# A change to a kernel

A Trainium2 kernel in raw Bass. Each change is traced through the code before it is run; then its result is given, and at the end why.

## The inputs

From the reference program:

~~~python
D_MODEL = 1024
BATCH = 1
SEQ = 128
DEPTH = 1
DEC_BATCH = 1
DEC_SEQ = 1024
PAST_LEN = 128
GRID_W = 64
GLA_HEADS = 4
GLA_KEY = D_MODEL // 2
GLA_VAL = D_MODEL
GLA_DK = GLA_KEY // GLA_HEADS
GLA_DV = GLA_VAL // GLA_HEADS
GATE_RANK = 16
GLA_TAU = 16.0
GLA_CHUNK = 64
S5_WIDTH = D_MODEL
S5_GROUP = 16
S5_GROUPS = S5_WIDTH // S5_GROUP
S5_STATE = 64
S5_CHUNK = 128
LRU_WIDTH = 3 * D_MODEL // 2
LRU_BLOCK = 128
LRU_BLOCKS = LRU_WIDTH // LRU_BLOCK
LRU_CONV = 4
LRU_C = 8.0
MLP_HIDDEN = 4 * D_MODEL
ALPHA = (2.0 * DEPTH) ** 0.25
BETA = (8.0 * DEPTH) ** -0.25
IN_WIDTHS = (GLA_KEY, GLA_KEY, GLA_VAL, GLA_VAL, 2 * GATE_RANK, S5_WIDTH, LRU_WIDTH, LRU_WIDTH, 3 * D_MODEL)
IN_COLS = sum(IN_WIDTHS)
kernel_name = "hybrid_gla_s5_rglru_flow_step"
F32 = jnp.float32
~~~

The reference program's inputs, by name, type and shape:

~~~text
x_prompt: float32 [1, 128, 1024]
x_sample: float32 [1, 1024, 1024]
state_gla: float32 [1, 1, 2, 4, 128, 256]
state_s5_re: float32 [1, 1, 2, 64, 64]
state_s5_im: float32 [1, 1, 2, 64, 64]
state_lru: float32 [1, 1, 2, 1536]
c: float32 [1, 1024]
c_ctx: float32 [1024]
w_ada: float32 [1, 1024, 6144]
b_ada: float32 [1, 6144]
w_in: float32 [1, 1024, 10272]
gla_w_gate: float32 [1, 2, 16, 512]
gla_b_gate: float32 [1, 2, 512]
gla_norm_g: float32 [1, 1024]
s5_lam_re: float32 [1, 2, 64, 64]
s5_lam_im: float32 [1, 2, 64, 64]
s5_log_step: float32 [1, 2, 64]
s5_b_re: float32 [1, 64, 64, 16]
s5_b_im: float32 [1, 64, 64, 16]
s5_c_re: float32 [1, 64, 16, 64]
s5_c_im: float32 [1, 64, 16, 64]
s5_d: float32 [1, 1024]
s5_w_glu: float32 [1, 1024, 1024]
lru_conv_w: float32 [1, 4, 1536]
lru_conv_b: float32 [1, 1536]
lru_w_a: float32 [1, 2, 12, 128, 128]
lru_b_a: float32 [1, 2, 1536]
lru_w_i: float32 [1, 2, 12, 128, 128]
lru_b_i: float32 [1, 2, 1536]
lru_lam: float32 [1, 2, 1536]
w_br_gla: float32 [1, 1024, 1024]
w_br_s5: float32 [1, 1024, 1024]
w_br_lru: float32 [1, 1536, 1024]
w_out: float32 [1, 1024, 1024]
ln1_g: float32 [1, 1024]
ln1_b: float32 [1, 1024]
ln2_g: float32 [1, 1024]
ln2_b: float32 [1, 1024]
w_mlp_in: float32 [1, 1024, 4096]
w_mlp_out: float32 [1, 4096, 1024]
~~~

## The kernel

This version passes the check below. Parts that the changes do not touch are left out, as marked.

~~~python
from contextlib import ExitStack
import numpy as np
import concourse.bass as bass
from concourse import mybir
F32 = mybir.dt.float32
F32R = mybir.dt.float32r
I32 = mybir.dt.int32
ALU = mybir.AluOpType
ACT = mybir.ActivationFunctionType
P = 128
D = 1024
KD = D // P
TC = 128
TS = 1024
T = TC + TS
NB = 3
BW = T // NB
# ... lines 18 to 21 left out
HEADS = 4
DK = 128
DV = 256
RANK = 16
# ... lines 26 to 28 left out
LBLK = 12
# ... lines 30 to 39 left out
GROUPS = 64
S5P = 64
S5I = 16
SCH = 8
NCH = T // SCH
# ... lines 45 to 49 left out
UW = 1024
PROJ0 = 7
AHEAD = 3
AHEAD_BANK = (0, 1, 5, 6, 7, 2, 3, 4, 0)
GATE_BANK = (0, 1, 5)
AHEAD_UNITS = 5
U_AHEAD = 3
U_BANK = (0, 1, 2)
PAD_SLACK = 32
(PC_W, PC_B, PC_BA, PC_BI, PC_C, PC_H0, PC_NEG, PC_NEG2) = (0, 4, 5, 7, 9, 11, 13, 15)
NPC = 17
class Chain:
    def __init__(self, eng, sem, i=0, per=0):
        self.eng, self.sem, self.base, self.per, self.n = eng, sem, i * per, per, 0
# ... lines 64 to 81 left out
class Early:
    COLS = 4 * T + HEADS * DK + 4 * HEADS + NPAIR + T // 2 + 2 * UW
# ... lines 84 to 91 stand in the diff
        self.run = sb("run", [P, T], mybir.dt.bfloat16)
        self.hi, self.lo = sb("gla_hi", [P, UW], F32R), sb("gla_lo", [P, UW], F32R)
class Merge:
    LEAD = 2
    def __init__(self, core, ctx):
        def sb(name, shape, dt=F32):
            return ctx.enter_context(core.nc.sbuf_tensor(name, shape, dt))
        self.nc = core.nc
        self.raw, self.hi, self.lo = core.raw[::-1], core.hi[::-1], core.lo[::-1]
        self.x1 = sb("x1", [P, KD, T])
        self.y = sb("mrg_y", [P, LBLK, 2, T], F32R)
        self.cols = KD * T + 2 * LBLK * T
        self.yb = None
    def alloc_sems(self):
# ... lines 106 to 116 stand in the diff
        self.nc, self.ctx, self.dram = nc, ctx, dram
        self.zero = ctx.enter_context(nc.sbuf_tensor("zero", [P, 1], F32))[:, 0:1]
        self.psum = ctx.enter_context(nc.psum_tensor("bank", [P, 8 * 512], F32))
        self.bank = [self.psum[:, i * 512:(i + 1) * 512] for i in range(8)]
        self.stage, self.sems = 1, []
    def weight_buffers(self, ctx):
        self.raw, self.hi, self.lo = ([ctx.enter_context(self.nc.sbuf_tensor(f"w{self.stage}_{part}{s}", [P, UW], dt)) for s in range(2)]
                                      for part, dt in (("raw", F32), ("hi", F32R), ("lo", F32R)))
    def sem(self, name):
        self.sems.append(self.nc.alloc_semaphore(name=f"stage{self.stage}_{name}"))
        return self.sems[-1]
    def end_stage(self):
        self.nc.clear_and_free_semaphores(self.sems)
        self.nc.all_engine_barrier()
        self.stage, self.sems = self.stage + 1, []
def low_parts(pool, lo, raw, hi):
    for x in range(0, UW, UW // 4):
        part = slice(x, x + UW // 4)
        ins = pool.tensor_tensor(lo[:, part], raw[:, part], hi[:, part].bitcast(F32), ALU.subtract)
# ... lines 136 to 138 left out
        self.core = core
        self.raw, self.hi, self.lo = [r[:] for r in core.raw], core.hi, core.lo
        self.raw_in = [core.sem(f"{name}_raw_in{s}") for s in range(2)]
        self.hi_done = core.sem(f"{name}_hi_done")
        self.split_done = core.sem(f"{name}_split_done")
# ... lines 144 to 150 left out
    def load(self, sync, u, par, src, width=UW):
# ... lines 152 to 170 left out
    def split_lo(self, pool, u, par):
        pool.wait_ge(self.hi_done, u + 1)
        low_parts(pool, self.lo[par], self.raw[par], self.hi[par]).then_inc(self.split_done, 1)
# ... lines 174 to 190 left out
def modulate_and_lru(core, hhi, hlo, mod, lctx, gctx):
    nc, dram = core.nc, core.dram
    with ExitStack() as ctx:
        ctx.callback(core.end_stage)
        def sb(name, shape, dt=F32):
            return ctx.enter_context(nc.sbuf_tensor(name, shape, dt))
        def sem(name):
            return core.sem(name)
        NSR, NSC = 4, 5
        S = Stream(core, "lru")
        with ExitStack() as early:
            def tmp_sb(name, shape):
                return early.enter_context(nc.sbuf_tensor(name, shape, F32))
# ... lines 204 to 213 left out
        pre = Early(nc, gctx)
# ... lines 215 to 231 left out
        params = sb("lru_params", [P, LBLK, NPC])
# ... lines 233 to 240 left out
        (params_in, lw_in, lw_hi_done, lw_done, zero_done, z_done, c_done, dve_s, act_s, x_mm, x_free, y_mm,
         y_free, g_mm, g_free, conv_done, xh_done, xl_done, tanh_done, s_done, f_done, b_done, dir_done, y_done,
         y_out, fin_out) = (
            sem(n) for n in (
                "params_in", "lw_in", "lw_hi_done", "lw_done", "zero_done", "z_done", "c_done", "dve_s", "act_s",
                "x_mm", "x_free", "y_mm", "y_free", "g_mm", "g_free", "conv_done", "xh_done", "xl_done",
                "tanh_done", "s_done", "f_done", "b_done", "dir_done", "y_done", "y_out", "fin_out"))
# ... lines 248 to 252 left out
        x_in = [sem(f"x_in{k}") for k in range(KD)]
# ... lines 254 to 259 stand in the diff
        with nc.Block() as block:
            @block.sync
            def _(sync):
                sync.sem_inc(S.split_done, 2)
                def source(u):
                    return dram["lru_units"][u] if u < NEXT else dram["gla_units"][u - NEXT]
# ... lines 266 to 276 left out
                def load_row(m):
                    if m >= NSR:
                        sync.wait_ge(row_used, 2 * (m - NSR + 1))
                    sync.dma_start(wrow[m % NSR][:], dram["w_ada_rows"][m]).then_inc(wrow_in[m % NSR], 16)
# ... lines 281 to 316 left out
                sync.dma_start(params[:, :, 0:PC_NEG], dram["lru_params"]).then_inc(params_in, 16)
# ... lines 318 to 322 left out
                for i in range(LBLK):
                    if i:
                        store_y(i - 1)
                    load_y(i + 2)
# ... lines 327 to 333 stand in the diff
                sync.wait_ge(fin_out, 16)
                sync.wait_ge(y_out, 16 * LBLK)
                sync.wait_ge(S.split_done, 2 + NEXT + AHEAD_UNITS)
# ... lines 337 to 340 left out
            def _(pool):
                def gates_lo(i):
                    pool.wait_ge(lw_hi_done, i + 1)
                    pool.tensor_tensor(lw_lo[:], lw_raw[:], lw_hi[:].bitcast(F32), ALU.subtract).then_inc(lw_done, 1)
                pool.memset(core.zero, 0.0).then_inc(zero_done, 1)
                pool.memset(tiny[:], 1e-30).then_inc(zero_done, 1)
                S.split_lo(pool, 0, 0)
                S.split_lo(pool, 1, 1)
                gates_lo(0)
# ... lines 350 to 358 stand in the diff
                low_parts(pool, S.lo[1], S.raw[0], S.hi[1]).then_inc(S.split_done, 1)
            @block.tensor
            def _(pe):
                def band(u, b, out):
                    cols = slice(b * BW, (b + 1) * BW)
                    if b == 0:
                        pe.wait_ge(S.split_done, u + 3)
                    for k in range(KD):
                        w = slice(k * P, (k + 1) * P)
                        for n, (wts, r) in enumerate(((S.hi, hhi), (S.hi, hlo), (S.lo, hhi))):
                            mm = pe.matmul(out, wts[u % 2][:, w], r[:, k, cols],
# ... lines 370 to 384 left out
                def gates(i, first, count):
# ... lines 386 to 388 left out
                    for g in range(first, first + count):
                        n = GN * i + g
                        w = slice((g // NB) * P, (g // NB + 1) * P)
                        cols = slice(g % NB * BW, (g % NB + 1) * BW)
# ... lines 393 to 399 left out
                for m in range(NCOL):
                    pe.wait_ge(wcol_in[m % NSC], 16 * (m // NSC + 1))
                    for k in range(KD):
                        mm = pe.matmul(core.bank[7][:, 2 * m:2 * m + 2], wcol[m % NSC][:, k * P:(k + 1) * P],
                                       csilu[:, k, :], start=(k == 0), stop=(k == KD - 1))
                    mm.then_inc(col_used, 1)
# ... lines 406 to 408 left out
                for i in range(LBLK):
                    for b in range(NB):
                        if i + 1 < LBLK:
                            x_band(i + 1, b)
                        gates(i, 4 * b, 4)
# ... lines 414 to 417 left out
                for n in range(AHEAD * NB):
                    if n == 2:
# ... lines 420 to 429 stand in the diff
                    band(NEXT + n // NB, n % NB, core.bank[AHEAD_BANK[n]][:, 0:BW]).then_inc(gla_mm, 1)
            @block.scalar
            def _(act):
                def unit_hi(u):
                    if u == NEXT + 2:
                        act.wait_ge(gla_mm, NB)
                    if u <= NEXT + 2:
# ... lines 437 to 520 left out
                for i in range(LBLK):
# ... lines 522 to 528 left out
                            evac_y(i)
                            act.activation(warm[:], tiny[:], ACT.Sigmoid)
# ... lines 531 to 536 stand in the diff
                    if i + 1 < LBLK:
                        high_part(i + 1)
                    roots(i)
# ... lines 540 to 551 stand in the diff
                                   bias=pre.params[:, 0, 0:1]).then_inc(gate_free, 1)
                act.wait_ge(gate_free, NB)
                act.activation(pre.ki[:], pre.qd[:], ACT.Abs).then_inc(gla_a, 1)
                act.wait_ge(gla_a, 1)
                act.activation(pre.ki[:], pre.ki[:], ACT.Exp, scale=-1.0).then_inc(gla_a, 1)
                act.wait_ge(gla_a, 2)
                act.activation(pre.ki[:], pre.ki[:], ACT.Ln, bias=1.0).then_inc(ln_done, 1)
                act.wait_ge(S.raw_in[1], 16 * (LBLK + 2))
                act.activation(pre.hi[:], S.raw[1], ACT.Copy).then_inc(S.hi_done, 1)
                for b in range(NB):
                    act.wait_ge(gla_mm, NB + b + 1)
                    act.activation(pre.q[:, b * BW:(b + 1) * BW], core.bank[AHEAD_BANK[NB + b]][:, 0:BW], ACT.Copy,
                                   scale=DK ** -0.5).then_inc(q_done, 1)
                act.wait_ge(S.raw_in[0], 16 * (LBLK + 3))
                act.activation(S.hi[1][:], S.raw[0], ACT.Copy).then_inc(S.hi_done, 1)
            @block.vector
            def _(dve):
# ... lines 569 to 633 left out
                def modulation():
# ... lines 635 to 654 left out
                    for n in range(NB * KD + 1):
# ... lines 656 to 665 left out
                        if n:
                            b, k = divmod(n - 1, KD)
                            cols = slice(b * BW, (b + 1) * BW)
# ... lines 669 to 679 left out
                for i in range(LBLK):
# ... lines 681 to 685 left out
                    if i + 1 < LBLK:
# ... lines 687 to 692 stand in the diff
                dve.scalar_tensor_tensor(pre.qd[:], pre.qd[:], 0.0, pre.ki[:], ALU.min, ALU.subtract).then_inc(forgot, 1)
                dve.wait_ge(forgot, 1)
                st(dve.tensor_tensor_scan(pre.ki[:], pre.run[:], pre.qd[:], 0.0, ALU.mult, ALU.add))
                half = pre.ki[:].rearrange("p (n x) -> p n x", x=P)[:, :, 0:GCH]
                st(dve.tensor_copy(pre.mids[:], half[:, :, GCH - 1]))
                dve.tensor_tensor(half, half, pre.mids[:].unsqueeze(2).to_broadcast([P, NPAIR, GCH]),
                                  ALU.subtract).then_inc(cum_done, 1)
        return pre, s5_lam
def gla(core, hhi, hlo, pre, lam):
    nc, dram = core.nc, core.dram
    with ExitStack() as ctx:
        ctx.callback(core.end_stage)
        def sb(name, shape, dt=F32):
            return ctx.enter_context(nc.sbuf_tensor(name, shape, dt))
        def sem(name):
            return core.sem(name)
# ... lines 709 to 715 stand in the diff
        mids = [pre.mids, sb("mids1", [P, NPAIR])]
# ... lines 717 to 721 left out
        kt = [sb(f"kt{d}", [P, NPAIR, DK]) for d in range(2)]
# ... lines 723 to 736 left out
        (small_in, state_in, band_mm, band_free, item_mm, free_act, free_dve, act_s, dve_s, ln_done, cum_done, ec_done, ke_done,
         k_free, gated, sc_mm, st_done, o_mm, o_done, sq_done, vs_done, rs_done, gm_done, rm_done, final_done, const_done) = (
            sem(n) for n in (
                "small_in", "state_in", "band_mm", "band_free", "item_mm", "free_act", "free_dve", "act_s", "dve_s", "ln_done",
# ... lines 741 to 746 stand in the diff
        STEPS = [(0, n) for n in range(NPAIR)] + [(1, 0)] + [(1, n) for n in range(NPAIR - 1, 0, -1)]
        PIECES = ((0, 1, 2), (0, 2, 1))
        LAST = HEADS - 1
# ... lines 750 to 754 left out
        UNITS = [("glr", 0, 0), ("q", 0, 0), ("k", 0, 0), ("v", 0, 0), ("v", 0, 1)]
        SLOT = [0, 1, 0, 2, 1]
# ... lines 757 to 859 left out
        with nc.Block() as block:
            @block.sync
            def _(sync):
# ... lines 863 to 875 left out
                def load_cached(h):
                    if h:
                        sync.wait_ge(st_done, NSTEP * (h - 1) + NPAIR + 1)
                    for d in range(2):
                        sync.dma_start(cached[d][:], dram["state_gla"][HEADS * d + h]).then_inc(state_in, 16)
                def store_final(h, d):
                    sync.wait_ge(final_done, 2 * h + d + 1)
                    sync.dma_start(dram["new_gla"][HEADS * d + h], final[d][:]).then_inc(final_out[d], 16)
                def store_y(h, j):
                    w, b = (SILU if h < LAST else SILU_LAST)[j]
# ... lines 886 to 891 stand in the diff
                for u in (5, 6):
# ... lines 893 to 932 left out
            def _(pe):
                def band(n):
# ... lines 935 to 939 left out
                    cols = slice(b * BW, (b + 1) * BW)
                    for kk in range(KD):
                        w = slice(kk * P, (kk + 1) * P)
                        for x, (wts, r) in enumerate(((whi, hhi), (whi, hlo), (wlo, hhi))):
                            mm = pe.matmul(out, wts[SLOT[u]][:, w], r[:, kk, cols],
                                           start=(kk == 0 and x == 0), stop=(kk == KD - 1 and x == 2))
                    mm.then_inc(band_mm, 1)
                def item(key):
# ... lines 948 to 951 left out
                        pe.wait_ge(free_dve if on_dve else free_act, count)
# ... lines 953 to 960 stand in the diff
                        for y in range(NB):
                            mm = pe.transpose(out[:, y * P:(y + 1) * P], kp[:, y * P:(y + 1) * P], ident[:])
                    elif kind == "value":
                        u = UNITS.index(("v", h, 0))
                        if x == 0:
                            pe.wait_ge(S.split_done, u + 4)
                        n0 = VALUES[h][x]
                        toks = slice(n0 * P, (n0 + 1) * P)
                        for kk in range(KD):
                            sl = SLOT[u + kk // (KD // 2)]
                            w = slice(kk % (KD // 2) * DV, (kk % (KD // 2) + 1) * DV)
                            for y, (r, wts) in enumerate(((hhi, whi), (hlo, whi), (hhi, wlo))):
                                mm = pe.matmul(out[:, 0:DV], r[:, kk, toks], wts[sl][:, w],
                                               start=(kk == 0 and y == 0), stop=(kk == KD - 1 and y == 2))
                    else:
                        pe.wait_ge(vs_done, NB * h + x + 1)
                        mm = pe.matmul(out[:, 0:BW], ones[:], osq[(NB * h + x) % 2][:, 0, :], start=True, stop=True)
                    mm.then_inc(item_mm, 1)
                def scores(h, s):
                    g = NSTEP * h + s
                    d, n = STEPS[s]
                    cols = slice(n * P, (n + 1) * P)
# ... lines 983 to 992 left out
                    mm = pe.matmul(scores_psum(s), ki[d][:, cols], qd[d][:, cols], start=True, stop=True)
                    if end_state(s) is not None:
                        vals = vt[:, n, :] if n else vctx[:]
                        mm = pe.matmul(update_psum(s), kt[d][:, n, :], vals, start=True, stop=True)
                    mm.then_inc(sc_mm, 1)
                def outputs(h, s):
# ... lines 999 to 1005 left out
                    for w in range(2):
# ... lines 1007 to 1009 left out
                        if begun is not None:
                            mm = pe.matmul(out, begun[:, vc], qd[d][:, cols], start=False, stop=True)
# ... lines 1012 to 1029 left out
                for b in range(U_AHEAD):
                    cols = slice(b * BW, (b + 1) * BW)
                    for kk in range(KD):
                        w = slice(kk * P, (kk + 1) * P)
                        for x, (wts, r) in enumerate(((whi, hhi), (whi, hlo), (wlo, hhi))):
                            mm = pe.matmul(core.bank[U_BANK[b]][:, 0:BW], wts[SLOT[u0]][:, w], r[:, kk, cols],
                                           start=(kk == 0 and x == 0), stop=(kk == KD - 1 and x == 2))
                    mm.then_inc(u_mm, 1)
# ... lines 1038 to 1040 left out
            def _(act):
                st = Chain(act, act_s)
                def unit_hi(u):
# ... lines 1044 to 1046 left out
                    act.activation(whi[SLOT[u]][:], S.raw[u % 2], ACT.Copy).then_inc(S.hi_done, 1)
                def evac_band(n):
                    u, b = BANDS[n]
                    kind, h, w = UNITS[u]
# ... lines 1051 to 1059 stand in the diff
                            ins = act.activation(q[:, cols], src, ACT.Copy, scale=DK ** -0.5)
                        else:
                            ins = act.activation(k[:, cols], src, ACT.Copy)
                    elif h == LAST:
                        act.wait_ge(o_mm, NSTEP * LAST + NPAIR)
                        ins = act.activation((qd[0], ki[0])[w][:, cols], src, ACT.Silu)
# ... lines 1066 to 1071 left out
                def evac_item(key):
# ... lines 1073 to 1082 left out
                    elif kind == "key":
# ... lines 1084 to 1086 left out
                        ins = act.activation(kt[d][:, NB * y:NB * y + NB, :],
                                             src[:, 0:BW].rearrange("p (n m) -> p n m", n=NB), ACT.Copy)
                    else:
# ... lines 1090 to 1093 left out
                        act.activation(scale[:], scale[:], ACT.Exp, scale=-0.5).then_inc(rs_done, 1)
# ... lines 1095 to 1100 stand in the diff
                    act.activation(ki[d][:], ki[d][:], ACT.Ln, bias=1.0).then_inc(ln_done, 1)
                def decays(h, d):
                    act.wait_ge(cum_done, 2 * h + d + 1)
                    st.mark(act.activation(first[d][:], mids[d][:], ACT.Exp, scale=1.0 / GLA_TAU))
                    st(act.activation(qd[d][:], ki[d][:], ACT.Exp, scale=1.0 / GLA_TAU))
                    act.activation(ki[d][:], ki[d][:], ACT.Exp, scale=-1.0 / GLA_TAU).then_inc(ec_done, 1)
                def square(h, b):
                    y = norm_band(b)
                    act.wait_ge(o_done, NSTEP * h + FREED_AT[max(NB * y, 1)] + 1)
                    if NB * h + b >= 2:
                        hb, bb = divmod(NB * h + b - 2, NB)
# ... lines 1112 to 1117 stand in the diff
                for u in units_after(BEFORE):
# ... lines 1119 to 1121 left out
                for h in range(HEADS):
# ... lines 1123 to 1146 left out
            def _(dve):
# ... lines 1148 to 1246 left out
                def resonate(h, j):
                    w, b = (SILU if h < LAST else SILU_LAST)[j]
                    cols = slice(b * BW, (b + 1) * BW)
                    gain = (qd[0], ki[0])[w][:, cols] if h == LAST else rr[(2 * NB * h + j) % 2][:]
                    dve.wait_ge(band_free, FIRST_BAND["r", h, w] + NB - b)
                    ov = o[h % 2][:, w, cols]
                    dve.tensor_tensor(ov, ov, gain, ALU.mult).then_inc(rm_done, 1)
                dve.wait_ge(const_done, 6)
# ... lines 1255 to 1260 stand in the diff
                value(0, 2)
# ... lines 1262 to 1264 left out
                for h in range(HEADS):
# ... lines 1266 to 1321 left out
G4 = 4
NBT = GROUPS // G4
LAGS = SCH + 1
KW = SCH * S5I
def s5_and_gates(core, hhi, hlo, lam, merge):
    nc, dram = core.nc, core.dram
    with ExitStack() as ctx:
        ctx.callback(core.end_stage)
        def sb(name, shape, dt=F32):
            return ctx.enter_context(nc.sbuf_tensor(name, shape, dt))
        def sem(name):
            return core.sem(name)
        H1, H2 = slice(0, S5P), slice(S5P, P)
        UNITS_U, UNITS_G = KD, 3 * KD
        UNITS = UNITS_U + UNITS_G
        BANDS_U = NB * UNITS_U
        LEAD = 8
# ... lines 1339 to 1342 left out
        S = Stream(core, "s5")
        S.raw, S.hi, S.lo = S.raw[::-1], S.hi[::-1], S.lo[::-1]
# ... lines 1345 to 1347 left out
        cc = [sb(f"cc{c}", [P, GROUPS, S5I]) for c in "ri"]
        m8 = sb("m8", [P, GROUPS])
        inj = sb("inj", [P, 2, GROUPS])
        init = sb("s5_init", [P, 2, GROUPS])
        fins = sb("s5_fins", [P, 2, GROUPS])
        mask = sb("mask", [P, NCH])
        ident = sb("s5_ident", [P, P])
        gate = [sb(f"gate{s}", [P, T]) for s in range(2)]
        up = [g[:].rearrange("p (s c) -> p s c", s=SCH) for g in gate]
        with ExitStack() as early:
            def tmp_sb(name, shape):
                return early.enter_context(nc.sbuf_tensor(name, shape, F32))
# ... lines 1360 to 1378 left out
        lead_raw = [wall[:, k * T:(k + 1) * T] for k in range(Merge.LEAD)]
# ... lines 1380 to 1397 left out
        tab += [table_buffer(1)]
        yb = [sb(f"yb{s}", [P, G4, NCH]) for s in range(2)]
        kst = [sb(f"kst{s}", [P, KW]) for s in range(2)]
        warm = sb("s5_warm", [P, 1])
        sb("kst_pad", [P, 2 * (G4 - 1) * KW])
# ... lines 1403 to 1423 stand in the diff
        def w_view(bank):
# ... lines 1425 to 1437 left out
        T_ITEM, K_ITEM, Y_ITEM = [0], [], []
# ... lines 1439 to 1449 left out
        with nc.Block() as block:
            @block.sync
            def _(sync):
# ... lines 1453 to 1511 left out
                sync.sem_inc(const_done, 1)
# ... lines 1513 to 1515 left out
                for n in range(LAST + 1):
                    for u in units_from(n):
                        load_unit(u)
                    if n + 1 < NBT:
                        if n >= 2:
                            sync.wait_ge(item_done, Y_ITEM[n - 2] + 1 + 1)
                        load_u(n + 1)
# ... lines 1523 to 1528 stand in the diff
                        ks = kst[n % 2]
                        for g in range(G4):
                            r0 = 2 * S5I * g
                            sync.dma_start(kd[g, :, SCH * S5I:(2 * SCH - 1) * S5I],
                                           ks[r0:r0 + S5I, 0:(SCH - 1) * S5I]).then_inc(kd_out, 16)
                            sync.dma_start(kd[g, :, 0:(SCH - 1) * S5I],
                                           ks[r0 + S5I:r0 + 2 * S5I, S5I:SCH * S5I]).then_inc(kd_out, 16)
                        kd = dram["kd"][n * G4:(n + 1) * G4].rearrange("g j d i -> j g (d i)")
                    def state_weights():
                        sync.wait_ge(kd_out, KD_DMAS * (n + 1))
                        if n >= 2:
                            sync.wait_ge(item_done, Y_ITEM[n - 2] + 1 + 1)
                        for s in range(SCH):
                            d0 = (SCH - 1 - s) * S5I
# ... lines 1543 to 1556 stand in the diff
                            sync.dma_start(merge.x1[:, k, :], dram["y_lru"][k + 1]).then_inc(merge.y_in[k], 16)
                    elif n:
                        sync.wait_ge(item_free, Y_ITEM[n - 1] + 1 + 1)
                        m = n - 1
                        for t in range(SCH):
                            dst = dram["y_d"][m * G4 * S5I:(m + 1) * G4 * S5I].rearrange("(g i) t c -> i g t c", i=S5I)[:, :, t, :]
# ... lines 1563 to 1571 stand in the diff
                def input_weights(n):
                    gs = slice(n * G4, (n + 1) * G4)
# ... lines 1574 to 1576 left out
                    else:
                        pool.wait_ge(item_done, T_ITEM[n - 1] + 1 + 1)
# ... lines 1579 to 2073 left out
def merge_and_mlp(core, mod, merge):
    nc, dram = core.nc, core.dram
    with ExitStack() as ctx:
        ctx.callback(core.end_stage)
        core.sems += merge.sems
        def sb(name, shape, dt=F32):
            return ctx.enter_context(nc.sbuf_tensor(name, shape, dt))
        def sem(name):
            return core.sem(name)
        USED0 = 9
        LRU, GLU, GLA_, S5_, OUT = range(5)
# ... lines 2085 to 2089 left out
        core.raw, core.hi, core.lo = merge.raw, merge.hi, merge.lo
        S = Stream(core, "mrg")
# ... lines 2092 to 2110 left out
        y_out = [sem(f"y_out{s}") for s in range(2)]
# ... lines 2112 to 2141 left out
        SLOT = {U0 + n: slot for n, (_, slot) in enumerate(OUT_UNITS)}
# ... lines 2143 to 2167 left out
        for n, (kind, i, x, b, u) in enumerate(VISITS):
# ... lines 2169 to 2192 left out
        for ph, name, off in ((LRU, "y_lru", 1), (GLU, "y_d", 0), (GLA_, "y_gla", 2), (S5_, "y_s5", 0)):
# ... lines 2194 to 2215 left out
        def fill_act(act, f, src=None, slot=None):
# ... lines 2217 to 2231 left out
        def fill_dve(dve, f, src=None, slot=None):
# ... lines 2233 to 2239 left out
        with nc.Block() as block:
            @block.sync
            def _(sync):
# ... lines 2243 to 2247 left out
                def tile_of(src, idx, q, par):
                    sync.wait_ge(S.bank_free[par], 3 * q + 3)
                    sync.dma_start(gt[par][:], dram[src][bass.ds(idx, 1)].rearrange("a p n -> (a p) n")).then_inc(gt_in[par], 16)
# ... lines 2251 to 2254 left out
                def tile_unit(ph, m, par):
                    S.load(sync, UNIT[ph] + m, par, dram[WEIGHTS[ph]][bass.ds(m, 1)].rearrange("a p n -> (a p) n"))
                def load_row(a, used_rows):
                    if used_rows is not None:
                        sync.wait_ge(row_used, used_rows)
                    sync.dma_start(wrow, dram["w_ada_rows"][bass.ds(NROW + a, 1)].rearrange("a p n -> (a p) n")).then_inc(row_in, 16)
# ... lines 2261 to 2266 stand in the diff
                sync.wait_ge(merge.last_free, 2)
                for t in range(SCH):
                    dst = dram["y_d"][last * G4 * S5I:(last + 1) * G4 * S5I].rearrange("(g i) t c -> i g t c", i=S5I)[:, :, t, :]
                    sync.dma_start(dst, merge.yb[t * S5I:(t + 1) * S5I]).then_inc(merge.y_out[last % 2], 16)
                sync.wait_ge(merge.y_out[0], 128 * (NBT // 2))
# ... lines 2272 to 2275 left out
                    tile_of("gates", 2 * KD + m, m // 2, m % 2)
                load_row(0, None)
                lru_units(4)
                tile_of("gates", 2 * KD + 4, 2, 0)
                for m in range(5, KD):
                    lru_units(m)
                    tile_of("gates", 2 * KD + m, m // 2, m % 2)
# ... lines 2283 to 2286 left out
                load_row(7, 14)
                for m in range(2, KD):
                    tile_unit(GLU, m, m % 2)
                    load_row(6 + m, 12 + 2 * m)
                for m in range(2):
                    tile_unit(GLA_, m, m)
# ... lines 2293 to 2310 stand in the diff
                    sync.wait_ge(filled, FILL[OUT] + m + 1)
# ... lines 2312 to 2476 left out
            def _(act):
                act.sem_inc(hi_f, Merge.LEAD)
                act.wait_ge(merge.last_mm, 2)
                for x in range(2):
                    act.activation(merge.yb[:, 2 * x:2 * x + 2, :],
                                   core.bank[LAST_BANK[x]][:, 0:2 * NCH].rearrange("p (g c) -> p g c", c=NCH),
                                   ACT.Gelu_apprx_tanh).then_inc(merge.last_free, 1)
                for f in range(Merge.LEAD, LBLK):
                    fill_act(act, f)
                for s in range(2):
                    act.wait_ge(merge.y_out[s], 128 * (NBT // 2))
                for f in range(12, 16):
# ... lines 2489 to 2494 left out
                for m in range(KD):
                    if m < 2:
                        act.wait_ge(S.bank_free[m], 3 + 12 * GLU)
                    else:
                        act.wait_ge(y_out[m % 2], 16 * (m // 2))
# ... lines 2500 to 2865 left out
def build(nc, dram):
    with ExitStack() as ctx:
        core = Core(nc, ctx, dram)
        mod = ctx.enter_context(nc.sbuf_tensor("mod", [P, 6 * KD, 2], F32))
# ... lines 2870 to 2872 left out
        with ExitStack() as hctx:
            hhi = hctx.enter_context(nc.sbuf_tensor("hhi", [P, KD, T], F32R))
            hlo = hctx.enter_context(nc.sbuf_tensor("hlo", [P, KD, T], F32R))
# ... lines 2876 to 2880 left out
        ctx.enter_context(nc.sbuf_tensor("merge_hold", [P, merge.cols], F32))
# ... lines 2882 to 2896 left out
def layout(a):
    f = {n: np.asarray(v) for n, v in a.items()}
    cols = np.cumsum((0, 512, 512, 1024, 1024, 32, 1024, 1536, 1536, 3072))
    w_in = f["w_in"][0]
    part = [w_in[:, cols[n]:cols[n + 1]] for n in range(9)]
    q, k, v, r, glr, u, lx, ly, gates = part
# ... lines 2903 to 2912 left out
    out["lru_units"] = np.stack([ulx, uly], axis=1).reshape(2 * LBLK, P, UW)
    wa, wi = f["lru_w_a"][0], f["lru_w_i"][0]
    out["lru_w"] = np.ascontiguousarray(np.stack([wa[0], wi[0], wa[1], wi[1]], axis=1).transpose(0, 2, 1, 3)).reshape(LBLK, P, 4 * P)
    def rows(m):
        return m.reshape(-1, LBLK, P)
    prm = np.concatenate([rows(f["lru_conv_w"][0]), rows(f["lru_conv_b"][0]), rows(f["lru_b_a"][0]),
# ... lines 2919 to 2925 stand in the diff
    for h in range(HEADS):
        if h:
            seq += [ur[2 * h - 2], ur[2 * h - 1]]
        if h + 1 < HEADS:
# ... lines 2930 to 2938 stand in the diff
    out["gla_params"] = np.ascontiguousarray(prm.transpose(2, 1, 0))
    out["s5_units"] = np.concatenate([units(u, slice(None)), ug])
    out["s5_lam"] = np.ascontiguousarray(np.stack([f["s5_lam_re"][0], f["s5_lam_im"][0]]).transpose(0, 1, 3, 2)).reshape(2, P, GROUPS)
# ... lines 2942 to 2971 left out
    arrays, dram = {}, {}
    for name, a in layout(inputs).items():
        arrays[f"in_{name}"] = a
        dram[name] = nc.dram_tensor(f"in_{name}", a.shape, mybir.dt.from_np(a.dtype), kind="ExternalInput").ap()
    for name, shape in SCRATCH.items():
        dram[name] = nc.dram_tensor(f"mid_{name}", shape, F32, kind="Internal").ap()
    for name, shape in OUTPUTS.items():
        dram[name] = nc.dram_tensor(f"out_{name}", shape, F32, kind="ExternalOutput").ap()
# ... lines 2980 to 2986 left out
~~~

## The check

Each version is built for the chip and then run in the instruction-level simulator with its race detector on. The run must end, and the outputs must be finite and agree with the reference within bounds. A version can fail by a data race, a semaphore race, a deadlock, NaN or inf, wrong values, a read of memory that it has not written, or a refusal by the build. The simulator fills memory that was never written with NaN and refuses most reads of bytes that still belong to an earlier tile. The race detector takes semaphore waits and drains, with what follows from them, as order. Queue order serves between TensorE's matmuls and transposes, except in the row-tile case below; on another engine it does not order a compute instruction's write after an earlier compute instruction's read, whatever the distance. It also counts as data races, when nothing orders them, two engines on one PSUM bank and 32-partition quadrant, reads included; two matmuls from different row tiles of one tiling mode into one bank and quadrant; and two Pool instructions in which different Q7 cores both read or both write the same 16 partitions, the cores being counted from each operand's start partition. A wait on an engine's compute instruction covers its earlier compute instructions. Most reads of SBUF or PSUM bytes last written under another tensor's name are refused, padding included.

## Change 1, to the kernel above

~~~diff
--- before.py
+++ after.py
@@ -84,8 +84,8 @@
     def __init__(self, nc, ctx):
         def sb(name, shape, dt=F32):
             return ctx.enter_context(nc.sbuf_tensor(name, shape, dt))
-        self.glr, self.q = sb("glr", [P, T]), sb("q", [P, T])
-        self.wgate = sb("wgate", [P, HEADS, DK])
+        self.glr, self.q = sb("glr", [P, T], F32R), sb("q", [P, T])
+        self.wgate = sb("wgate", [P, HEADS, DK], F32R)
         self.params = sb("gla_params", [P, HEADS, 4])
         self.qd, self.ki = sb("qd0", [P, T]), sb("ki0", [P, T])
         self.mids = sb("mids0", [P, NPAIR])
@@ -106,11 +106,12 @@
         def sem(name):
             return self.nc.alloc_semaphore(name=f"lead_{name}")
         self.y_out = [sem(f"y_out{s}") for s in range(2)]
+        self.gate_out, self.fin_out = [sem(f"gate_out{s}") for s in range(2)], sem("fin_out")
         self.y_in = [sem(f"y_in{k}") for k in range(KD)]
         self.w_in = [sem(f"w_in{s}") for s in range(2)]
         self.w_hi, self.w_lo, self.y_hi, self.y_lo, self.last_mm, self.last_free = (
             sem(n) for n in ("w_hi", "w_lo", "y_hi", "y_lo", "last_mm", "last_free"))
-        self.sems = self.y_out + self.y_in + self.w_in + [self.w_hi, self.w_lo, self.y_hi, self.y_lo, self.last_mm,
+        self.sems = self.y_out + self.gate_out + [self.fin_out] + self.y_in + self.w_in + [self.w_hi, self.w_lo, self.y_hi, self.y_lo, self.last_mm,
                                                           self.last_free]
 class Core:
     def __init__(self, nc, ctx, dram):
@@ -254,6 +255,8 @@
         gla_mm, glr_done, gla_small, gate_mm, gate_free, ln_done, forgot, cum_done, q_done = (
             sem(n) for n in ("gla_mm", "glr_done", "gla_small", "gate_mm", "gate_free", "ln_done", "forgot", "cum_done", "q_done"))
         gla_a = sem("gla_a")
+        wgate_in, wgate_hi, wgate_done, glr_hi = (sem(n) for n in ("wgate_in", "wgate_hi", "wgate_done", "glr_hi"))
+        wgate_raw = pre.ki[:, 0:HEADS * DK].rearrange("p (n k) -> p n k", k=DK)
         GN = 4 * NB
         NEXT = 2 * LBLK
         NCOL = NMOD1 - NROW
@@ -327,7 +330,7 @@
                     load_x(i + 3)
                     load_gates(i + 2)
                     if i == 2:
-                        sync.dma_start(pre.wgate[0:64], dram["gla_wgate"]).then_inc(gla_small, 16)
+                        sync.dma_start(wgate_raw, dram["gla_wgate"][0]).then_inc(wgate_in, 16)
                         sync.dma_start(pre.params[:], dram["gla_params"]).then_inc(gla_small, 16)
                 store_y(LBLK - 1)
                 sync.dma_start(dram["new_lru"], fin[:]).then_inc(fin_out, 16)
@@ -350,9 +353,17 @@
                 S.split_lo(pool, 2, 0)
                 for i in range(LBLK):
                     S.split_lo(pool, 2 * i + 3, 1)
-                    S.split_lo(pool, 2 * i + 4, 0)
                     if i + 1 < LBLK:
+                        S.split_lo(pool, 2 * i + 4, 0)
                         gates_lo(i + 1)
+                pool.wait_ge(S.split_done, 2 + NEXT + 2)
+                for b in range(NB):
+                    cols = slice(b * BW, (b + 1) * BW)
+                    pool.wait_ge(glr_hi, b + 1)
+                    pool.tensor_tensor(pre.glr[32:64, cols], pre.ki[32:64, cols], pre.glr[32:64, cols].bitcast(F32),
+                                       ALU.subtract).then_inc(glr_done, 1)
+                    pool.wait_ge(glr_done, b + 1)
+                S.split_lo(pool, NEXT + 2, 0)
                 pool.wait_ge(S.hi_done, NEXT + 4)
                 low_parts(pool, pre.lo, S.raw[1], pre.hi).then_inc(S.split_done, 1)
                 pool.wait_ge(S.hi_done, NEXT + 5)
@@ -420,10 +431,10 @@
                         pe.wait_ge(g_free, GN * LBLK)
                     if n == 2 * NB - 1:
                         pe.wait_ge(glr_done, NB)
-                        pe.wait_ge(gla_small, 32)
+                        pe.wait_ge(wgate_done, 1)
                         for b in range(NB):
-                            pe.matmul(core.bank[GATE_BANK[b]][:, 0:BW], pre.wgate[0:RANK, 0, :],
-                                      pre.glr[0:RANK, b * BW:(b + 1) * BW], start=True, stop=True).then_inc(gate_mm, 1)
+                            pe.matmul(core.bank[GATE_BANK[b]][:, 0:BW], pre.wgate[:, 0, :],
+                                      pre.glr[:, b * BW:(b + 1) * BW], start=True, stop=True).then_inc(gate_mm, 1)
                         pe.wait_ge(y_free, NB * LBLK)
                     if n == AHEAD * NB - 1:
                         pe.wait_ge(gate_free, 1)
@@ -531,6 +542,9 @@
                     if i + 1 < LBLK:
                         unit_hi(2 * i + 4)
                     gates_hi(i + 1)
+                    if i == 4:
+                        act.wait_ge(wgate_in, 16)
+                        act.activation(pre.wgate[:], wgate_raw, ACT.Copy).then_inc(wgate_hi, 1)
                     if i == 0:
                         act.wait_ge(c_done, 1)
                     decays(i)
@@ -540,12 +554,14 @@
                     if i + 1 < LBLK:
                         act.activation(warm[:], tiny[:], ACT.Sigmoid)
                 evac_y(LBLK - 1)
+                act.wait_ge(wgate_done, 1)
                 for b in range(NB):
                     act.wait_ge(gla_mm, b + 1)
-                    act.activation(pre.glr[:, b * BW:(b + 1) * BW], core.bank[AHEAD_BANK[b]][:, 0:BW],
-                                   ACT.Copy).then_inc(glr_done, 1)
+                    src = core.bank[AHEAD_BANK[b]]
+                    act.activation(pre.ki[32:64, b * BW:(b + 1) * BW], src[32:64, 0:BW], ACT.Copy)
+                    act.activation(pre.glr[:, b * BW:(b + 1) * BW], src[:, 0:BW], ACT.Copy).then_inc(glr_hi, 1)
                 unit_hi(NEXT + 2)
-                act.wait_ge(gla_small, 32)
+                act.wait_ge(gla_small, 16)
                 for b in range(NB):
                     act.wait_ge(gate_mm, b + 1)
                     act.activation(pre.qd[:, b * BW:(b + 1) * BW], core.bank[GATE_BANK[b]][:, 0:BW], ACT.Identity,
@@ -687,6 +703,10 @@
                         low_part(i + 1)
                     scans(i)
                     combine(i)
+                    if i == 5:
+                        dve.wait_ge(wgate_hi, 1)
+                        dve.tensor_tensor(pre.wgate[64:96], wgate_raw[64:96], pre.wgate[64:96].bitcast(F32),
+                                          ALU.subtract).then_inc(wgate_done, 1)
                 st(dve.memset(pre.run[:], 1.0))
                 st(dve.memset(pre.run[:, ::GCH], 0.0))
                 dve.wait_ge(ln_done, 1)
@@ -709,7 +729,8 @@
         S = Stream(core, "gla")
         whi = S.hi + [pre.hi]
         wlo = S.lo + [pre.lo]
-        glr, wgate, params, q, run = pre.glr, pre.wgate, pre.params, pre.q, pre.run
+        glr, params, q, run = pre.glr, pre.params, pre.q, pre.run
+        wgate = [pre.wgate, sb("wgate1", [P, HEADS, DK], F32R)]
         k = sb("k", [P, T])
         qd = [pre.qd, sb("qd1", [P, T])]
         ki = [pre.ki, sb("ki1", [P, T])]
@@ -741,6 +762,8 @@
                 "cum_done", "ec_done", "ke_done", "k_free", "gated", "sc_mm", "st_done", "o_mm", "o_done", "sq_done", "vs_done",
                 "rs_done", "gm_done", "rm_done", "final_done", "const_done"))
         lam_in, u_mm = sem("lam_in"), sem("u_mm")
+        wgate_in, wgate_hi, wgate_done = sem("wgate_in"), sem("wgate_hi"), sem("wgate_done")
+        wgate_raw = ki[1][:, 0:HEADS * DK].rearrange("p (n k) -> p n k", k=DK)
         y_out = [sem(f"y_out{b}") for b in range(NB)]
         final_out = [sem(f"final_out{d}") for d in range(2)]
         NSTEP = 2 * NPAIR
@@ -886,6 +909,7 @@
                     cols = slice(b * BW, (b + 1) * BW)
                     sync.wait_ge(rm_done, 2 * NB * h + j + 1)
                     sync.dma_start(dram["y_gla"][2 * h + 2 + w][:, cols], o[h % 2][:, w, cols]).then_inc(y_out[b], 16)
+                sync.dma_start(wgate_raw, dram["gla_wgate"][1]).then_inc(wgate_in, 16)
                 sync.dma_start(ident[:], dram["ident"]).then_inc(small_in, 16)
                 sync.dma_start(keep[:], dram["keep"]).then_inc(small_in, 16)
                 load_cached(0)
@@ -953,8 +977,9 @@
                     out = core.bank[6 + n % 2]
                     cols = slice(x * BW, (x + 1) * BW)
                     if kind == "gate":
-                        mm = pe.matmul(out[:, 0:BW], wgate[32 * d:32 * d + RANK, h, :], glr[32 * d:32 * d + RANK, cols],
-                                       start=True, stop=True)
+                        if (h, d, x) == (0, 1, 0):
+                            pe.wait_ge(wgate_done, 1)
+                        mm = pe.matmul(out[:, 0:BW], wgate[d][:, h, :], glr[:, cols], start=True, stop=True)
                     elif kind == "key":
                         pe.wait_ge(ke_done, NB * (2 * h + d) + x + 1)
                         kp = kep[(NB * (2 * h + d) + x) % 2]
@@ -1051,9 +1076,7 @@
                     cols = slice(b * BW, (b + 1) * BW)
                     src = band_bank(n)
                     act.wait_ge(band_mm, n + 1)
-                    if kind == "glr":
-                        ins = act.activation(glr[:, cols], src, ACT.Copy)
-                    elif kind in "qk":
+                    if kind in "qk":
                         if h:
                             act.wait_ge(gated if kind == "q" else k_free, 2 * h)
                         if kind == "q":
@@ -1095,6 +1118,8 @@
                         return
                     ins.then_inc(free_act, 1)
                 def log_gates(h, d):
+                    if (h, d) == (0, 1):
+                        act.wait_ge(wgate_done, 1)
                     act.wait_ge(free_act, FREED[ITEM["gate", h, d, NB - 1]][1])
                     st(act.activation(ki[d][:], qd[d][:], ACT.Abs))
                     st(act.activation(ki[d][:], ki[d][:], ACT.Exp, scale=-1.0))
@@ -1112,6 +1137,8 @@
                         act.wait_ge(item_mm, ITEM["var", hb, 0, bb] + 1)
                     act.activation(osq[(NB * h + b) % 2][:], o[h % 2][:, :, y * BW:(y + 1) * BW], ACT.Square).then_inc(sq_done, 1)
                 decays(0, 0)
+                act.wait_ge(wgate_in, 16)
+                act.activation(wgate[1][:], wgate_raw, ACT.Copy).then_inc(wgate_hi, 1)
                 for n in range(2 * NB, PRE_BANDS):
                     evac_band(n)
                 act.wait_ge(const_done, 6)
@@ -1255,6 +1282,9 @@
                 keys(0, 0)
                 ended(0, 0, 0)
                 value(0, 0)
+                dve.wait_ge(wgate_hi, 1)
+                dve.tensor_tensor(wgate[1][64:96], wgate_raw[64:96], wgate[1][64:96].bitcast(F32),
+                                  ALU.subtract).then_inc(wgate_done, 1)
                 ended(0, 0, 1)
                 queries(0, 0)
                 value(0, 1)
@@ -1403,21 +1433,20 @@
         v = sb("s5v", [P, 2, G4, NCH])
         (p_in, act_p, trig, dve_s, pw_done, pq_done, bb_done, lag_mm, lag_done, lag_out, tab_done, tab_in0, tab_in1,
          band_done, band_free, item_done, item_free, w_done, w_free, wt_done, ca_done, pool_s, coef_done, bblk_done,
-         scan_done, rot_done, fin_s, hn_done, kd_out, fin_out, const_done) = (
+         scan_done, rot_done, fin_s, hn_done, kd_out, const_done) = (
             sem(n) for n in (
                 "p_in", "act_p", "trig", "dve_s", "pw_done", "pq_done", "bb_done", "lag_mm", "lag_done", "lag_out",
                 "tab_done", "tab_in0", "tab_in1", "band_done", "band_free", "item_done", "item_free", "w_done", "w_free",
                 "wt_done", "ca_done", "pool_s", "coef_done", "bblk_done", "scan_done", "rot_done", "fin_s", "hn_done",
-                "kd_out", "fin_out", "const_done"))
+                "kd_out", "const_done"))
         blk_clear = sem("blk_clear")
         tab_out = [sem(f"tab_out{s}") for s in range(2)]
         ub_in = [sem(f"ub_in{s}") for s in range(3)]
         wia_in = [sem(f"wia_in{s}") for s in range(2)]
         u_st = [sem(f"u_st{s}") for s in range(2)]
-        gate_out = [sem(f"s5_gate_out{s}") for s in range(2)]
         tab_in = [tab_in0, tab_in1]
         merge.alloc_sems()
-        y_out, merge.yb = merge.y_out, yb[(NBT - 1) % 2]
+        y_out, gate_out, fin_out, merge.yb = merge.y_out, merge.gate_out, merge.fin_out, yb[(NBT - 1) % 2]
         GATED = 3 + BANDS_U + NB * UNITS_G
         bank_r = core.psum[:, 4 * 512:6 * 512].rearrange("p (b x) -> p b x", b=2)
         bank_i = core.psum[:, 6 * 512:8 * 512].rearrange("p (b x) -> p b x", b=2)
@@ -1523,6 +1552,15 @@
                         if n >= 1:
                             sync.wait_ge(rot_done, n)
                         load_tab(n + 1)
+                    if n == NBT - 1:
+                        sync.wait_ge(S.split_done, UNITS - 2 + 3)
+                        sync.dma_start(merge.raw[0][:], dram["w_br_lru"][0][:, 0:UW]).then_inc(merge.w_in[0], 16)
+                        sync.wait_ge(S.split_done, UNITS - 1 + 3)
+                        sync.dma_start(merge.raw[1][:, 0:4 * P], dram["w_br_lru"][0][:, UW:UW + 4 * P]).then_inc(merge.w_in[1], 16)
+                        sync.wait_ge(item_done, T_ITEM[NBT - 1] + 1 + 1)
+                        sync.wait_ge(w_done, NBT)
+                        for k in range(Merge.LEAD):
+                            sync.dma_start(lead_raw[k], dram["y_lru"][k + 1]).then_inc(merge.y_in[k], 16)
                     if n < NBT:
                         sync.wait_ge(item_free, K_ITEM[n] + 1)
                         kd = dram["kd"][n * G4:(n + 1) * G4].rearrange("g j d i -> g j (d i)")
@@ -1543,14 +1581,6 @@
                             sync.dma_start(wias[n % 2][s * S5I:(s + 1) * S5I], kd[:, :, d0:d0 + P]).then_inc(wia_in[n % 2], 16)
                     if n == NBT - 1:
                         state_weights()
-                        sync.wait_ge(S.split_done, UNITS - 2 + 3)
-                        sync.dma_start(merge.raw[0][:], dram["w_br_lru"][0][:, 0:UW]).then_inc(merge.w_in[0], 16)
-                        sync.wait_ge(item_done, T_ITEM[NBT - 1] + 1 + 1)
-                        sync.wait_ge(w_done, NBT)
-                        for k in range(Merge.LEAD):
-                            sync.dma_start(lead_raw[k], dram["y_lru"][k + 1]).then_inc(merge.y_in[k], 16)
-                        sync.wait_ge(S.split_done, UNITS - 1 + 3)
-                        sync.dma_start(merge.raw[1][:, 0:4 * P], dram["w_br_lru"][0][:, UW:UW + 4 * P]).then_inc(merge.w_in[1], 16)
                     if n == LAST:
                         sync.wait_ge(band_done, GATED)
                         for k in range(Merge.LEAD, KD):
@@ -1563,9 +1593,6 @@
                             sync.dma_start(dst, yb[m % 2][t * S5I:(t + 1) * S5I]).then_inc(y_out[m % 2], 16)
                     if n < NBT - 1:
                         state_weights()
-                sync.wait_ge(fin_out, 16)
-                for s in range(2):
-                    sync.wait_ge(gate_out[s], 16 * (UNITS_G // 2))
             @block.gpsimd
             def _(pool):
                 st = Chain(pool, pool_s)
@@ -2261,6 +2288,9 @@
                 for f in range(KD, LBLK):
                     sync.dma_start(yin[f % 4][:], dram["y_lru"][f + 1]).then_inc(yin_in[f % 4], 16)
                 lru_units(1)
+                sync.wait_ge(merge.fin_out, 16)
+                for s in range(2):
+                    sync.wait_ge(merge.gate_out[s], 16 * (3 * KD // 2))
                 tile_of("gates", 2 * KD, 0, 0)
                 tile_of("gates", 2 * KD + 1, 0, 1)
                 last = NBT - 1
@@ -2293,18 +2323,12 @@
                     load_row(14 + m, 28 + 2 * m)
                 for s in range(2):
                     sync.wait_ge(y_out[s], 16 * (KD // 2))
-                for m in range(2):
-                    tile_of("gates", m, 4 * GLA_, m)
-                load_row(16, 32)
-                for m in range(2, KD):
-                    tile_unit(GLA_, m, m % 2)
-                    tile_of("gates", m, 4 * GLA_ + m // 2, m % 2)
-                    load_row(15 + m, 30 + 2 * m)
-                for m in range(KD):
-                    tile_unit(S5_, m, m % 2)
-                    tile_of("gates", KD + m, 4 * S5_ + m // 2, m % 2)
-                    load_row(23 + m, 46 + 2 * m)
-                load_row(31, 62)
+                for n in range(2 * KD):
+                    if n >= 1 and n + 1 < 2 * KD:
+                        tile_unit((GLA_, S5_)[(n + 1) // KD], (n + 1) % KD, (n + 1) % 2)
+                    ph, m = (GLA_, S5_)[n // KD], n % KD
+                    tile_of("gates", n, 4 * ph + m // 2, m % 2)
+                    load_row(2 * KD + n, 4 * KD + 2 * n)
                 def load(u):
                     S.load(sync, u, u % 2, source(u))
                 def load_x(m):
@@ -2919,7 +2943,8 @@
                           rows(f["lru_b_i"][0]), rows(f["lru_lam"][0]), rows(f["state_lru"][0, 0])], axis=0)
     out["lru_params"] = np.ascontiguousarray(prm.transpose(2, 1, 0))
     pad = np.zeros((D, P), np.float32)
-    pad[:, 0:RANK], pad[:, 32:32 + RANK] = glr[:, 0:RANK], glr[:, RANK:]
+    for part in range(3):
+        pad[:, 2 * RANK * part:2 * RANK * (part + 1)] = glr
     uq, uk, ur = (units(m, slice(None)) for m in (q, k, r))
     uv = np.ascontiguousarray(v.reshape(2, KD // 2, P, HEADS, DV).transpose(3, 0, 2, 1, 4)).reshape(2 * HEADS, P, UW)
     seq = [units(pad, slice(None))[0], uq[0], uk[0], uv[0], uv[1]]
@@ -2930,9 +2955,11 @@
             seq += [uk[h + 1], uq[h + 1], uv[2 * h + 2], uv[2 * h + 3]]
     seq += [ur[2 * HEADS - 2], ur[2 * HEADS - 1]]
     out["gla_units"] = np.stack(seq)
-    wgate = np.zeros((64, HEADS, DK), np.float32)
+    wgate = np.zeros((2, P, HEADS, DK), np.float32)
     for e in range(2):
-        wgate[32 * e:32 * e + RANK] = f["gla_w_gate"][0, e].reshape(RANK, HEADS, DK)
+        for part in range(3):
+            r0 = 2 * RANK * part + RANK * e
+            wgate[e, r0:r0 + RANK] = f["gla_w_gate"][0, e].reshape(RANK, HEADS, DK)
     out["gla_wgate"] = wgate
     prm = np.concatenate([f["gla_b_gate"][0].reshape(2, HEADS, P),
                           f["gla_norm_g"][0].reshape(HEADS, 2, P).transpose(1, 0, 2)], axis=0)
~~~

### Trace

1. The hunks in order.
 - Early: `glr` and `wgate` become F32R.
 - Merge: new semaphores `gate_out[0..1]` and `fin_out`, cleared with `merge.sems`.
 - LRU stage: four semaphores; `wgate_raw` is a view of `pre.ki` columns 0..511, filled by DMA at i == 2.
 - LRU Pool: the unit 26 split moves behind three in-place subtractions on `pre.glr[32:64]`.
 - LRU PE: gate matmuls over 128 rows, banks 0, 1, 5.
 - LRU Act and DVE: high copy of wgate at i == 4, low part at i == 5, glr through `glr_hi`.
 - GLA: new `wgate1`, raw in `ki[1]`, three semaphores, and the `glr` evacuation branch removed.
 - S5: `gate_out` and `fin_out` come from merge, lead loads move earlier, and the closing waits on both are removed.
 - Merge sync: those waits appear before `tile_of("gates", 2 * KD, 0, 0)`; the later load loop is merged.
 - Layout: three copies of glr columns; wgate is `[2, 128, 4, 128]`.

2. Values of the gate product. Rows 0..31 hold high weight × high glr, rows 32..63 high weight × low glr, rows 64..95 low weight × high glr, and rows 96..127 are zero on both sides. `wgate[e]` is zero on the other direction's 16 rows. The sum is hi·hi + hi·lo + lo·hi. Both matmul operands are F32R, 384 columns fit a bank, and the shapes agree.

3. Does the split count still work? Two initial increments plus units 0..25 give 28, which is `2 + NEXT + 2`. Unit 26 makes 29, and the last two low parts make 31, equal to `2 + NEXT + AHEAD_UNITS`. PE units 24 and 25 need 27 and 28, both given before the glr work. PE asks for `glr_done` 3 at n == 5, while Act needs only `gla_mm` 3 from n == 2. No cycle forms.

4. Do Q7 cores clash? An operand starting at partition 32 counts its cores from there, unlike the full-height splits. `pool.wait_ge(S.split_done, 28)` orders the earlier ones, and each `pool.wait_ge(glr_done, b + 1)` orders the next. Inputs and output share the range 32..63, with no PSUM operand, so Pool may run them.

5. Reuse of `pre.ki` in LRU. Sync i == 2 fills it; Act at i == 4 has already needed gates 5, which sync loads at i == 3, so `wgate_in` does not hang. DVE at i == 5 waits on `wgate_hi`. Act's later writes to `pre.ki[32:64]` follow `wgate_done`, which covers the DVE read and, through `wgate_hi`, Act's own earlier read. `glr_hi` covers both Act copies. The final Abs write follows `gate_mm`, hence `glr_done` and the Pool reads. The DVE inputs both start at 64, in one quadrant.

6. `gla_small` now receives one DMA, 16, and Act waits for 16. The gate matmuls in banks 0, 1, 5 follow `glr_done` 3, so the PSUM reads by Act are finished.

7. GLA. DMA writes `ki1`, Act copies after `wgate_in`, DVE subtracts after `wgate_hi`, and PE's first direction-1 gate waits on `wgate_done`. `log_gates(0, 1)` waits for it before overwriting `ki[1]`. A cycle would need `value(0, 0)` to follow gate (0,1,0) on PE; the item list is left out, and nothing printed shows that order. `wgate1` adds 2 KiB; no total can be formed. Band evacuation starts at n = 6, so the removed glr branch is not reached.

8. S5 lead loads. They keep their waits on `split_done`, `item_done` and `w_done` and move before the kd stores of the last n. The needed events come from other engines; the printed lines show no dependence of `w_done` NBT on the last kd store. Whether a left-out Pool line makes one cannot be told.

9. The removed closing waits. They were `sync.wait_ge(fin_out, 16)` and `gate_out[s]` at 16 * 12. They protected, among other things, the DRAM rows and the SBUF sources `gate[s]` and `fins`. In merge the DRAM side is closed by the new waits before the first gates tile. Is the SBUF side closed?

10. Where `gate` and `fins` lie. `hhi` and `hlo` take 8T each. `x1` takes 8T and `mrg_y` 24T, and `merge_hold` has the same 32T columns at the place freed by `hctx`. S5 loads `merge.x1` only after `band_done` GATED, which fits x1 over `hhi`. Then y[0..3] lie over `hlo`, and y[4..11] lie over the next 16T = 18432 columns, where S5's tensors begin. The printed ones are cc 2048, m8 64, inj 128, init 128, then `fins`, mask 144, ident 128, and `gate` 2304. Unless left-out tensors before them are very large, `fins` and `gate` fall under y[5] to y[7] or so.

11. Who writes there in merge? Act runs `for f in range(Merge.LEAD, LBLK): fill_act(act, f)` after only `merge.last_mm`; its printed waits for `merge.y_out` come later, and those semaphores count other DMAs. Sync first waits for `fin_out` and `gate_out` after the yin loads and `lru_units(1)`, and fills 2..7 take x1 data already loaded. An engine barrier does not await these DMAs, which Act issues; the Trainium skill says only the full completion count shows that a DMA is finished. Thus the last two gate stores and the fins store may still be reading SBUF while a fill writes it. Left-out fill lines could hold a wait, but the diff adds none there.

12. The merge load loop. n = 0..15 loads gates n at slot `4 * ph + m // 2` and rows 16..31 with 32 + 2n, as before. Units n+1 = 2..15 are loaded one ahead, GLA 2..7 then S5 0..7, with the same parities. The order closes.

13. Weighing. The gate arithmetic and its waits hold. The forecast fault is the unordered overwrite of S5's store sources after the closing waits were removed, a race by ordering whatever the timing. It depends on an allocation only partly visible, so some doubt stays.

Verdict before the run: it fails with a data race (chance of passing: 46 in 100).

### Result

The version failed with a data race.

~~~text
RaceCondition: Single-core race (core 0)
WRITE(mrg_y) without proper synchronization with prior op READ(s5_fins) that updates lead_fin_out to 16, but this WRITE only waited on lead_fin_out >= 0 since its last clear or decrement (16 increments before that are not counted). The prior op is SDMA packets on HWDGE queue of Activation (qActDynamicHW) engines 0,1,2,3,4,5,6,7,8,9,10,11,12,13,14,15 (#24 on engine 0).
Prior Instruction I-14960 : ACT DMACopy wait:S[stage3_fin_s]>=32 out=[dt.float32@out_new_s5_set:[[128, 128], [1, 128]]] in=[dt.float32@s5_fins_set:[[128, 128], [1, 128]]] queue=qActDynamicHW mode=Copy oob_is_err=True cce_op=AluOpType.bypass single_packet=False ant_dge_precooked=True  update:S[lead_fin_out]+=16
Current Instruction I-24684 : DVE TensorTensor wait:S[stage4_hi_f]>=7 out=[dt.float32r@mrg_y_set+14976:[[27648, 128], [1, 1152]]] in=[dt.float32@x1_set+6912:[[9216, 128], [1, 1152]], dt.float32@mrg_y_set+13824:[[27648, 128], [1, 1152]]] op=AluOpType.subtract  update:S[stage4_filled]++1
~~~

## Trying a fix

Step 11 found it: `s5_fins` is the source read, and the `mrg_y` write at 14976 = 13 × 1152 is unit 6's low part, after `stage4_hi_f` 7 but no `lead_fin_out`. A repair must order all fills after `fin_out` and both `gate_out` semaphores; Act's fill loop heads them.

~~~diff
--- before.py
+++ after.py
@@ -2506,4 +2506,7 @@
                                    core.bank[LAST_BANK[x]][:, 0:2 * NCH].rearrange("p (g c) -> p g c", c=NCH),
                                    ACT.Gelu_apprx_tanh).then_inc(merge.last_free, 1)
+                act.wait_ge(merge.fin_out, 16)
+                for s in range(2):
+                    act.wait_ge(merge.gate_out[s], 16 * (3 * KD // 2))
                 for f in range(Merge.LEAD, LBLK):
                     fill_act(act, f)
~~~

Act's fills now follow the full counts 16 and 192, and DVE's low parts likely inherit that through `hi_f`. The stores were issued in the previous stage, so the waits cannot form a cycle, and `last_free` is still raised first. The sync waits keep guarding the DRAM rows. `gate` follows `fins` by 400 columns and so lies under `mrg_y` too. The risk is a hidden fault in the moved S5 loads or the merged load loop. Chance of passing: 83 in 100.

The patched version passed the check.

The pass confirms the cause and shows no second fault in the simulator; the patched version was not run on a chip. The patch closes the race but over-orders: "must order all fills" is false, since only those over `s5_fins` and the gate buffers need it. Act's fills 2 to 5 wait too, though `mrg_y` blocks 2 to 5 lie before `s5_fins` and the gate buffers. "Act's fill loop heads them" rests on left-out lines of `fill_act` and `fill_dve`; the message's wait on `stage4_hi_f` 7, which is `Merge.LEAD` plus the fills 2 to 6, bears it out for unit 6.

## Why change 1 failed

An engine may overwrite a buffer that an output DMA reads only once that DMA's read is known to be finished, here by its full completion count. The Trainium skill says data movement is finished only at that count, so on a chip too the store could send overwritten bytes. Before the change, the closing waits of the S5 stage, followed by `all_engine_barrier`, protected both `s5_fins` and the gate buffers.

The trace in hindsight. The forecast was right, and by the real cause: steps 9 to 11 decided it. The fill is inside step 11's "fills 2..7", and the place inside step 10's "y[5] to y[7] or so". Step 10 rested on left-out tensors: the printed ones before `fins` sum to 2368 columns, which alone would give y[5]; the message settles the place. Step 11's doubt about an unseen wait is settled for `fin_out`. No run reports its claim on the gate stores, but the printed order puts the gate buffers just behind `fins`, under `mrg_y`. Steps 7 and 8 rested on left-out lines; the patched version keeps those changes and passes, which settles them for the check.

To carry over. When closing waits on output DMAs move into the next stage, check every engine that writes the reused SBUF of the DMA sources, and not only the queue that later reads the DRAM rows.
